# A change to a kernel

A Trainium2 kernel in Tile for eight cores. Each change is traced through the code before it is run; then its result is given, and at the end why.

## The inputs

From the reference program:

~~~python
D_MODEL = 1024
BATCH = 1
SEQ = 1024
DEPTH = 2
GRID_W = 64
CTX_LEN = 256
N_MIXERS = 4
ATT_HEADS = 8
ATT_DK = 64
ATT_DV = 2 * ATT_DK
ATT_QK_WIDTH = ATT_HEADS * 2 * ATT_DK
ATT_WIDTH = ATT_HEADS * ATT_DV
Q_BLOCK = 128
ROPE_BASE = 10000.0
CONF_WIDTH = D_MODEL
CONF_KW = 31
SC_WIDTH = D_MODEL
SC_KW = 3
POOL_WIDTH = D_MODEL
POOL_WINDOWS = (2, 4, 8, 16)
POOL_GROUP = POOL_WIDTH // len(POOL_WINDOWS)
DEEPNORM_ALPHA = (2 * DEPTH) ** 0.25
DEEPNORM_BETA = (8 * DEPTH) ** -0.25
LN_EPS = 1e-5
kernel_name = "hybrid_interleaved_diffusion_block"
_drawn_inputs = setup_float32
def setup_float32(seed: int = 0) -> dict:
    key = jax.random.key(0)
    ks = iter(jax.random.split(key, 64))
    nrm = lambda shape, s: jax.random.normal(next(ks), shape, jnp.float32) * s
    nA, nB, nC, nD = (_layers_of_kind(k) for k in range(N_MIXERS))
    D = D_MODEL
    return {
        "x": nrm((BATCH, SEQ, D), 1.0),
        "c": nrm((BATCH, D), 1.0),
        "ctx": nrm((BATCH, CTX_LEN, D), 1.0),
        "c_ctx": nrm((D,), 1.0),
        "mod_w": nrm((DEPTH, D, 3 * D), D ** -0.5),
        "mod_b": nrm((DEPTH, 3 * D), 0.02),
        "ln_g": 1.0 + nrm((DEPTH, D), 0.05),
        "ln_b": nrm((DEPTH, D), 0.02),
        "attn_w_in": nrm((nA, D, 2 * ATT_QK_WIDTH + 2 * ATT_WIDTH), D ** -0.5),
        "attn_w_out": nrm((nA, ATT_WIDTH, D), ATT_WIDTH ** -0.5 * DEEPNORM_BETA),
        "attn_lambda_q1": nrm((nA, ATT_DK), 0.1),
        "attn_lambda_k1": nrm((nA, ATT_DK), 0.1),
        "attn_lambda_q2": nrm((nA, ATT_DK), 0.1),
        "attn_lambda_k2": nrm((nA, ATT_DK), 0.1),
        "attn_subln_g": 1.0 + nrm((nA, ATT_DV), 0.05),
        "conf_w_in": nrm((nB, D, 3 * CONF_WIDTH), D ** -0.5),
        "conf_dw_w": nrm((nB, CONF_KW, CONF_WIDTH), CONF_KW ** -0.5),
        "conf_dw_b": nrm((nB, CONF_WIDTH), 0.02),
        "conf_ln_g": 1.0 + nrm((nB, CONF_WIDTH), 0.05),
        "conf_ln_b": nrm((nB, CONF_WIDTH), 0.02),
        "conf_w_out": nrm((nB, CONF_WIDTH, D), CONF_WIDTH ** -0.5 * DEEPNORM_BETA),
        "sc_w_in": nrm((nC, D, 4 * SC_WIDTH), D ** -0.5),
        "sc_conv_w": nrm((nC, SC_KW, SC_WIDTH), SC_KW ** -0.5),
        "sc_w_out": nrm((nC, SC_WIDTH, D), SC_WIDTH ** -0.5 * DEEPNORM_BETA),
        "pool_w_in": nrm((nD, D, 2 * POOL_WIDTH), D ** -0.5),
        "pool_w_group": nrm((nD, len(POOL_WINDOWS), POOL_GROUP, POOL_GROUP), POOL_GROUP ** -0.5),
        "pool_scale": 1.0 + nrm((nD, POOL_WIDTH), 0.1),
        "pool_w_out": nrm((nD, POOL_WIDTH, D), POOL_WIDTH ** -0.5 * DEEPNORM_BETA),
    }
def setup_float32(seed=0):
    import zlib
    import numpy as np
    out = dict(_drawn_inputs(seed))
    spreads = {}
    factors = {'mod_b': 5.643,
     'attn_lambda_q1': 200.0,
     'attn_lambda_q2': 45.952,
     'attn_lambda_k2': 23.464,
     'attn_subln_g': 8.0,
     'conf_dw_b': 8.0,
     'conf_ln_g': 8.0,
     'conf_ln_b': 29.984}
    for name, (base, spread) in spreads.items():
        noise = np.random.default_rng([zlib.crc32(name.encode()), seed]).standard_normal(out[name].shape)
        drawn = base * np.exp(spread * noise) if base else spread * noise
        out[name] = __import__('jax').numpy.asarray(drawn.astype(out[name].dtype))
    for name, factor in factors.items():
        out[name] = (out[name] * factor).astype(out[name].dtype)
    return out
def setup_inputs():
    return {k: jnp.asarray(v).astype(jnp.bfloat16) for k, v in setup_float32(0).items()}
~~~

## The kernel

This version passes the check below.

~~~python
import math
import numpy as np
import ml_dtypes
import concourse.bass as bass
from concourse import mybir
from concourse.libnrt import logical_to_physical_core_id, get_dma_mask_from_physical
BF = mybir.dt.bfloat16
F32 = mybir.dt.float32
AF = mybir.ActivationFunctionType
OP = mybir.AluOpType
AX = mybir.AxisListType
G = [list(range(8))]
W8 = ("core_a", "core_b", "hbm")
ALPHA = math.sqrt(2.0)
EPS = 1e-5
def input_shard_spec():
    return {
        "x": (None, W8, None),
        "ctx": (None, W8, None),
        "mod_w": (None, None, W8),
        "mod_b": (None, W8),
        "conf_dw_w": (None, None, W8),
        "conf_dw_b": (None, W8),
    }
def _consts():
    bf = ml_dtypes.bfloat16
    t = np.arange(1024)
    inv = 1.0 / (10000.0 ** (np.arange(0, 32, 2, dtype=np.float32) / 32))
    ar = (t // 64)[:, None] * inv[None]
    ac = (t % 64)[:, None] * inv[None]
    ang = np.concatenate([ar, ar, ac, ac], -1).astype(np.float32)
    cos = np.concatenate([np.cos(ang).T] * 2, 0)
    sin = np.concatenate([np.sin(ang).T] * 2, 0)
    rm = np.zeros((128, 128), np.float32)
    for b in range(0, 128, 32):
        for i in range(16):
            rm[b + 16 + i, b + i] = -1.0
            rm[b + i, b + 16 + i] = 1.0
    e4 = np.zeros((128, 32), np.float32)
    for p in range(128):
        e4[p, p % 32] = 1.0
    msk = np.zeros((128, 4), np.float32)
    sel = np.zeros((128, 8), np.float32)
    for p in range(31):
        msk[p, p % 4] = 0.5
        sel[p, p // 4] = 1.0
    cb = np.concatenate([np.eye(128), rm, e4, msk, sel, np.ones((128, 128))], 1).astype(bf)
    cf = np.concatenate([np.eye(128), np.ones((128, 128))], 1).astype(np.float32)
    return cb, cf, cos.astype(bf), sin.astype(bf)
def kernel(tc, ins, outs):
    nc = tc.nc
    out = outs[0]
    pid = nc.partition_id()
    cbn, cfn, cosn, sinn = _consts()
    d_cb = nc.inline_tensor(cbn, "k_cb")
    d_cf = nc.inline_tensor(cfn, "k_cf")
    d_cos = nc.inline_tensor(cosn, "k_cos")
    d_sin = nc.inline_tensor(sinn, "k_sin")
    with tc.sbuf_pool(name="sb", bufs=1) as sb, tc.sbuf_pool(name="wk", bufs=2) as wk, \
            tc.psum_pool(name="ps", bufs=1) as pp, \
            tc.manual_schedule(engines={mybir.EngineType.PE, mybir.EngineType.DVE, mybir.EngineType.Activation}):
        def S(shape, dt, name, tag=None):
            return sb.tile(shape, dt, name=name, tag=tag or name)
        def big():
            return pp.tile([128, 1024], F32, name="big", tag="big", bufs=2)
        def av(name):
            return pp.tile([128, 512], F32, name=name, tag="av", bufs=3)
        def misc(shape, dt):
            return pp.tile(shape, dt, name="misc", tag="misc", bufs=1)
        ld = nc.sync.dma_start
        xo = S([128, 1024], BF, "xo")
        co = S([32, 1024], BF, "co")
        crow = S([16, 128], BF, "crow")
        cb = S([128, 428], BF, "cb")
        cf = S([128, 256], F32, "cf")
        warm = S([128, 512], BF, "warm")
        nc.vector.memset(warm[:], 0.0)
        mw0 = S([128, 8, 384], BF, "mw0", "mw")
        mb = S([1, 2, 384], BF, "mb")
        nc.scalar.dma_start(out=crow[0:8, :], in_=ins["c"].rearrange("o (k p) -> (o k) p", p=128))
        nc.scalar.dma_start(out=crow[8:16, :], in_=ins["c_ctx"].rearrange("(k p) -> k p", p=128))
        ld(out=xo[:], in_=ins["x"][0])
        ld(out=cb[:], in_=d_cb[:])
        ld(out=co[:], in_=ins["ctx"][0])
        ld(out=mw0[:], in_=ins["mod_w"][0].rearrange("(k p) n -> p k n", p=128))
        ld(out=mb[:], in_=ins["mod_b"].rearrange("(o l) n -> o l n", o=1))
        wact = S([1, 1], F32, "wact")
        nc.scalar.activation(wact[:], warm[0:1, 0:1], AF.Tanh)
        def fill(n):
            fp_ = pp.tile([128, 512], F32, name="fill", tag="misc", bufs=1)
            for _ in range(n):
                nc.tensor.matmul(fp_[:], lhsT=warm[:, 0:128], rhs=warm[:], start=True, stop=True)
        fill(5)
        wi = ins["attn_w_in"][0].rearrange("(k p) n -> p k n", p=128)
        wvz = S([128, 8, 256], BF, "wvz")
        wa = [S([128, 8, 128], BF, f"wa{j}") for j in range(2)]
        ld(out=wa[0][:], in_=wi[:, :, bass.ds(pid * 128, 128)])
        ident = cb[:, 0:128]
        rm = cb[:, 128:256]
        e4 = cb[:, 256:288]
        msk = cb[0:32, 288:292]
        sel = cb[0:32, 292:300]
        onesb = cb[:, 300:428]
        identf = cf[:, 0:128]
        onesf = cf[:, 128:256]
        mm = nc.tensor.matmul
        negh = S([128, 1], F32, "negh")
        nc.gpsimd.memset(negh[:], -0.5)
        def tr(o, i, idn):
            mm(o, lhsT=i, rhs=idn, start=True, stop=True, is_transpose=True)
        xT = S([128, 8, 160], BF, "xT")
        def xtr(j):
            tps = pp.tile([128, 2, 160], BF, name="tps", tag="av", bufs=3)
            for i in range(2):
                k = 2 * j + i
                tr(tps[:, i, 0:128], xo[:, 128 * k:128 * k + 128], ident)
                tr(tps[:, i, 128:160], co[:, 128 * k:128 * k + 128], cb[0:32, 0:32])
            nc.vector.tensor_copy(xT[:, 2 * j:2 * j + 2, :], tps[:])
        xtr(0)
        cth = S([16, 128], F32, "cth")
        nc.scalar.activation(cth[:], crow[:], AF.Tanh, scale=0.5)
        csl = S([16, 128], BF, "csl")
        nc.vector.scalar_tensor_tensor(csl[:], cth[:], 1.0, crow[:], op0=OP.add, op1=OP.mult)
        ctp = misc([128, 16], BF)
        tr(ctp[:], csl[:], cb[0:16, 0:16])
        cT = S([128, 2, 8], BF, "cT")
        nc.vector.tensor_scalar_mul(cT[:].rearrange("p a b -> p (a b)"), ctp[:], 0.5)
        xal = S([128, 4, 8, 2, 160], BF, "xal", "xal")
        xall = [xal[:, j] for j in range(4)]
        colev = []
        def modcol(l, mw):
            mps = misc([128, 3, 2], F32)
            for i in range(3):
                cs = slice(128 * i, 128 * i + 128)
                for k in range(8):
                    mm(mps[:, i, :], lhsT=mw[:, k, cs], rhs=cT[:, :, k], start=(i == 0 and k == 0), stop=False, skip_group_check=True)
                mm(mps[:, i, :], lhsT=mb[0:1, l, cs], rhs=onesb[0:1, 0:2], start=False, stop=True, skip_group_check=True)
            col = S([128, 6], F32, f"mcol{l}")
            colev.append(nc.vector.tensor_copy(col[:].rearrange("p (a b) -> p a b", a=3), mps[:]))
            return col
        for j in range(1, 4):
            xtr(j)
        col0 = modcol(0, mw0)
        fill(7)
        mcr = [S([128, 24, 2], F32, f"modc{l}") for l in range(2)]
        with tc.collective(replica_groups=G, shared_outs=[xal[:], mcr[0][:]], sems=5) as cc:
            def agx(j):
                return cc.remote_dma_broadcast_einops(xall[j], xT[:, 2 * j:2 * j + 2, :], remote_sem=cc.sems[j],
                                                      repeat="R p k f -> S p R k f")
            n0 = agx(0)
            nr = cc.remote_dma_broadcast_einops(mcr[0][:].rearrange("p (r i) w -> p r (i w)", i=3), col0[:], remote_sem=cc.sems[4], repeat="R p f -> S p R f")
            fence0 = cc.wait_inc(cc.sems[0], n0, acquire=[xall[0]], block_collective=True)
            n1, n2, n3 = agx(1), agx(2), agx(3)
            cc.wait_inc(cc.sems[4], nr, acquire=[mcr[0][:]])
            cc.wait_inc(cc.sems[1], n1, acquire=[xall[1]])
            cc.wait_inc(cc.sems[2], n2, acquire=[xall[2]])
            fence1 = cc.wait_inc(cc.sems[3], n3, acquire=[xall[3]])
        def after(inst, fence):
            tc.add_manual_dep(inst.ins, fence.ins.name, mybir.DependencyInfo(mybir.DependencyClass.Sync, mybir.DependencyReason.DATA))
        def ldl(fence, **kw):
            after(nc.sync.dma_start(**kw), fence)
        ldl(colev[0], out=wa[1][:], in_=wi[:, :, bass.ds(pid * 128 + 1024, 128)])
        for j in (2, 3):
            ldl(fence1, out=wvz[:, :, 128 * (j - 2):128 * (j - 2) + 128], in_=wi[:, :, bass.ds(pid * 128 + j * 1024, 128)])
        mw1 = S([128, 8, 384], BF, "mw1", "mw")
        ldl(fence1, out=mw1[:], in_=ins["mod_w"][1].rearrange("(k p) n -> p k n", p=128))
        cos = S([128, 1024], BF, "cos")
        sin = S([128, 1024], BF, "sin")
        ldl(fence1, out=cos[:], in_=d_cos[:])
        ldl(fence1, out=sin[:], in_=d_sin[:])
        ldl(fence1, out=cf[:], in_=d_cf[:])
        def modcols(l):
            sc = mcr[l]
            nc.vector.tensor_scalar_add(sc[:, 8:16, :], sc[:, 8:16, :], 1.0)
            return sc
        def gate_fold(l, w, mc):
            gc = S([128, 8], F32, f"gatec{l}")
            nc.vector.tensor_scalar_mul(gc[:], mc[:, 16:24, 0], (0.25 if l else 1.0) / ALPHA)
            gd = S([128, 8, 128], BF, f"gated{l}", "gated")
            for k in range(8):
                nc.vector.tensor_scalar_mul(gd[:, k, :], ident, gc[:, k:k + 1])
            gr = S([128, 1024], BF, f"gater{l}", "gater")
            for h in range(2):
                ps = misc([128, 512], F32)
                mm(ps[:], lhsT=onesb, rhs=gd[:, 4 * h:4 * h + 4, :].rearrange("p a b -> p (a b)"), start=True, stop=True)
                nc.vector.tensor_copy(gr[:, 512 * h:512 * h + 512], ps[:])
            if w is None:
                return gr
            for k in range(8):
                nc.vector.tensor_mul(w[:, k, :], w[:, k, :], gr[:])
        mc0 = modcols(0)
        hx = [S([128, 1024], BF, f"hx{k}") for k in range(8)]
        hc = [S([128, 256], BF, f"hc{k}") for k in range(8)]
        for k in range(8):
            xa = xall[k // 2]
            nc.vector.tensor_scalar(hx[k][:].rearrange("p (r f) -> p r f", r=8), xa[:, :, k % 2, 0:128],
                                    mc0[:, 8 + k, 0:1], mc0[:, k, 0:1], op0=OP.mult, op1=OP.add)
            nc.scalar.activation(hc[k][:].rearrange("p (r f) -> p r f", r=8), xa[:, :, k % 2, 128:160], AF.Identity,
                                 scale=mc0[:, 8 + k, 1:2], bias=mc0[:, k, 1:2])
        qps, kps, kcps = big(), big(), av("kcps")
        for kk in (range(0, 2), range(2, 4), range(4, 6), range(6, 8)):
            for ps, w in ((qps, wa[0]), (kps, wa[1])):
                for k in kk:
                    for h in range(2):
                        mm(ps[:, 512 * h:512 * h + 512], lhsT=w[:, k, :], rhs=hx[k][:, 512 * h:512 * h + 512],
                           start=(k == 0), stop=(k == 7))
            for k in kk:
                mm(kcps[:, 0:256], lhsT=wa[1][:, k, :], rhs=hc[k][:], start=(k == 0), stop=(k == 7))
        qz = [[S([128, 512], BF, f"q{m}{h}") for h in range(2)] for m in range(2)]
        for h in range(2):
            nc.gpsimd.memset(qz[0][h][64:128, :], 0.0)
            nc.gpsimd.memset(qz[1][h][0:64, :], 0.0)
        lq = S([64, 4], BF, "lq")
        for j, n in enumerate(["attn_lambda_q1", "attn_lambda_k1", "attn_lambda_q2", "attn_lambda_k2"]):
            ldl(fence1, out=lq[:, j:j + 1], in_=ins[n].rearrange("o p -> p o"))
        sg = S([128, 128], BF, "sg")
        ldl(fence1, out=sg[:], in_=ins["attn_subln_g"][0].partition_broadcast(128))
        vrow = S([33, 128], BF, "vrow")
        ldl(fence1, out=vrow[0:8, :], in_=ins["conf_ln_g"].rearrange("o (k p) -> (o k) p", p=128))
        ldl(fence1, out=vrow[8:16, :], in_=ins["conf_ln_b"].rearrange("o (k p) -> (o k) p", p=128))
        ldl(fence1, out=vrow[16:24, :], in_=ins["ln_g"][0:1].rearrange("o (k p) -> (o k) p", p=128))
        ldl(fence1, out=vrow[24:32, :], in_=ins["ln_b"][0:1].rearrange("o (k p) -> (o k) p", p=128))
        ldl(fence1, out=vrow[32:33, :], in_=ins["conf_dw_b"][:])
        wcr = S([32, 128], BF, "wcr")
        nc.vector.memset(wcr[:], 0.0)
        ldl(fence1, out=wcr[0:31, :], in_=ins["conf_dw_w"][0])
        wo = S([128, 8, 1024], BF, "wo")
        ldl(fence1, out=wo[:], in_=ins["attn_w_out"][0].rearrange("(k p) n -> p k n", p=128))
        rq_ps = {}
        kTs = [S([128, 512], BF, "kT0"), S([128, 512], BF, "kT1"), S([128, 256], BF, "kTc")]
        qbs = {}
        def evac(which, h):
            qb = wk.tile([128, 512], BF, name="qb", bufs=4)
            nc.scalar.copy(qb[:], (qps if which == "q" else kps)[:, 512 * h:512 * h + 512])
            qbs[which, h] = qb
        def rope(which, h, ps):
            sl = slice(512 * h, 512 * h + 512)
            qb = qbs[which, h]
            mm(ps[:], lhsT=rm, rhs=qb[:], start=True, stop=True)
            t1 = wk.tile([128, 512], BF, name="t1")
            t2 = wk.tile([128, 512], BF, name="t2")
            nc.vector.tensor_mul(t1[:], qb[:], cos[:, sl])
            nc.vector.tensor_mul(t2[:], ps[:], sin[:, sl])
            if which == "q":
                nc.vector.tensor_add(qz[0][h][0:64, :], t1[0:64, :], t2[0:64, :])
                nc.vector.tensor_add(qz[1][h][64:128, :], t1[64:128, :], t2[64:128, :])
            else:
                nc.vector.tensor_add(kTs[h][:], t1[:], t2[:])
        vts = [S([128, 2, 129], BF, f"vt{p}") for p in range(5)]
        for p in range(5):
            nc.gpsimd.memset(vts[p][:, :, 128:129], 1.0)
        gz = S([128, 8, 128], F32, "gz")
        sg4 = S([128, 128], F32, "sg4")
        def vz(p, ps):
            for i in range(2):
                t = 2 * p + i
                for k in range(8):
                    mm(ps[:, 256 * i:256 * i + 256], lhsT=hx[k][:, 128 * t:128 * t + 128], rhs=wvz[:, k, :],
                       start=(k == 0), stop=(k == 7))
            pv = ps[:].rearrange("p (a b) -> p a b", a=2)
            th = wk.tile([128, 2, 128], F32, name="th")
            nc.scalar.activation(th[:], pv[:, :, 128:256], AF.Tanh, scale=0.5)
            nc.vector.tensor_copy(vts[p][:, :, 0:128], pv[:, :, 0:128])
            nc.vector.scalar_tensor_tensor(gz[:, 2 * p:2 * p + 2, :], th[:], 1.0, pv[:, :, 128:256],
                                           op0=OP.add, op1=OP.mult)
            nc.gpsimd.tensor_tensor(out=gz[:, 2 * p:2 * p + 2, :], in0=gz[:, 2 * p:2 * p + 2, :],
                                    in1=sg4[:].unsqueeze(1).to_broadcast([128, 2, 128]), op=OP.mult)
        def vctx():
            ps = misc([128, 512], F32)
            for i in range(2):
                for k in range(8):
                    mm(ps[:, 128 * i:128 * i + 128], lhsT=hc[k][:, 128 * i:128 * i + 128], rhs=wvz[:, k, 0:128],
                       start=(k == 0), stop=(k == 7))
            nc.vector.tensor_copy(vts[4][:, :, 0:128], ps[:, 0:256].rearrange("p (a b) -> p a b", a=2))
        wc = []
        rowb = []
        W = {}
        def rsqrt_(dst, var, eps):
            n = dst.shape[1]
            ve = wk.tile([128, 4], F32, name="ve")
            nc.vector.tensor_scalar_add(ve[:, 0:n], var, eps)
            nc.gpsimd.tensor_tensor(out=dst, in0=ve[:, 0:n], in1=negh[:].to_broadcast([128, n]), op=OP.pow)
        def prep_mod1():
            col1 = modcol(1, mw1)
            with tc.collective(replica_groups=G, shared_outs=[mcr[1][:]], sems=1) as cc:
                n = cc.remote_dma_broadcast_einops(mcr[1][:].rearrange("p (r i) w -> p r (i w)", i=3), col1[:],
                                                   remote_sem=cc.sems[0], repeat="R p f -> S p R f")
                fence2 = cc.wait_inc(cc.sems[0], n, acquire=[mcr[1][:]])
            wci = ins["conf_w_in"][0].rearrange("(k p) n -> p k n", p=128)
            for k in range(8):
                w = S([128, 3072], BF, f"wc{k}")
                ldl(fence2, out=w[:], in_=wci[:, k, :])
                wc.append(w)
            for nm in ("ln_g", "ln_b"):
                t = S([128, 1024], BF, f"{nm}0")
                ldl(fence2, out=t[:], in_=ins[nm][0].partition_broadcast(128))
                rowb.append(t)
            W["fence2"] = fence2
        def load_wco():
            wco = S([128, 8, 1024], BF, "wco", "xal")
            ldl(W["fence2"], out=wco[:], in_=ins["conf_w_out"][0].rearrange("(k p) n -> p k n", p=128))
            W["wco"] = wco
        evac("q", 0)
        evac("k", 0)
        evac("q", 1)
        evac("k", 1)
        nc.scalar.copy(kTs[2][:], kcps[:, 0:256])
        nc.vector.tensor_scalar_mul(sg4[:], sg[:], 0.4)
        vz(0, av("vz"))
        rope("q", 0, av("rq"))
        rope("k", 0, av("rq"))
        vz(1, av("vz"))
        def prep_lambda():
            lpf = S([64, 2], F32, "lpf")
            nc.vector.tensor_mul(lpf[:, 0:1], lq[:, 0:1], lq[:, 1:2])
            nc.vector.tensor_mul(lpf[:, 1:2], lq[:, 2:3], lq[:, 3:4])
            lps = misc([128, 2], F32)
            mm(lps[:], lhsT=onesf[0:64, :], rhs=lpf[:], start=True, stop=True)
            le = S([128, 2], F32, "le")
            nc.scalar.activation(le[:], lps[:], AF.Exp)
            nlam = S([128, 1], F32, "nlam")
            nc.vector.scalar_tensor_tensor(nlam[:], le[:, 1:2], -0.2, le[:, 0:1], op0=OP.add, op1=OP.subtract)
            W["nlam"] = nlam
        def prep_vec():
            mc1 = modcols(1)
            vps = misc([128, 33], BF)
            tr(vps[:], vrow[:], cb[0:33, 0:33])
            vcol = S([128, 33], F32, "vcol")
            nc.vector.tensor_copy(vcol[:], vps[:])
            acol = S([128, 8], F32, "acol")
            bcol = S([128, 8], F32, "bcol")
            nc.vector.tensor_mul(acol[:], vcol[:, 16:24], mc1[:, 8:16, 0])
            nc.vector.tensor_mul(bcol[:], vcol[:, 24:32], mc1[:, 8:16, 0])
            nc.vector.tensor_add(bcol[:], bcol[:], mc1[:, 0:8, 0])
            W["mc1"], W["vcol"], W["acol"], W["bcol"] = mc1, vcol, acol, bcol
        def prep_conv():
            wrep = S([32, 4, 4, 32], BF, "wrep")
            nc.gpsimd.tensor_tensor(out=wrep[:], in0=wcr[:].rearrange("p (g c) -> p g c", g=4).unsqueeze(2).to_broadcast([32, 4, 4, 32]),
                                    in1=msk.unsqueeze(1).unsqueeze(3).to_broadcast([32, 4, 4, 32]), op=OP.mult)
            wps = misc([128, 32], F32)
            for g in range(4):
                mm(wps[:, 8 * g:8 * g + 8], lhsT=wrep[:, g].rearrange("p s c -> p (s c)"), rhs=sel, start=True, stop=True)
            wcol = S([128, 32], BF, "wcol")
            nc.vector.tensor_copy(wcol[:], wps[:])
            w4 = S([128, 32, 32], BF, "w4")
            nc.gpsimd.tensor_tensor(out=w4[:], in0=wcol[:].unsqueeze(2).to_broadcast([128, 32, 32]),
                                    in1=e4.unsqueeze(1).to_broadcast([128, 32, 32]), op=OP.mult)
            u4 = S([128, 4, 1056], BF, "u4", "mw")
            nc.gpsimd.memset(u4[:, :, 0:16], 0.0)
            nc.gpsimd.memset(u4[:, :, 1036:1056], 0.0)
            W["w4"], W["u4"] = w4, u4
        def gfold(l, key, ks):
            def f():
                w = wo if l == 0 else W["wco"]
                for k in ks:
                    nc.vector.tensor_mul(w[:, k, :], w[:, k, :], W[key][:])
            return f
        def post0():
            tp = misc([128, 4, 128], BF)
            for i in range(4):
                tr(tp[:, i, :], ys[i][:], ident)
            nc.vector.tensor_copy(yT[:, 0:4, :], tp[:])
        ys = [S([128, 128], BF, f"ys{i}") for i in range(4)]
        hooks = {(0, 0): lambda: rope("k", 1, misc([128, 512], F32)), (0, 1): lambda: vz(2, misc([128, 512], F32)),
                 (0, 2): prep_mod1, (0, 3): lambda: vz(3, misc([128, 512], F32)), (0, 4): lambda: (vctx(), load_wco()),
                 (0, 5): lambda: rope("q", 1, misc([128, 512], F32)), (0, 6): prep_lambda,
                 (0, 7): lambda: W.update(gr0=gate_fold(0, None, mc0)), (0, 8): prep_conv,
                 (1, 2): post0, (1, 3): gfold(0, "gr0", (0, 1)), (1, 4): gfold(0, "gr0", (2, 3)), (1, 5): gfold(0, "gr0", (4, 5)),
                 (1, 6): gfold(0, "gr0", (6, 7)), (1, 7): prep_vec, (1, 8): lambda: W.update(gr1=gate_fold(1, None, W["mc1"]))}
        yT = S([128, 8, 128], BF, "yT")
        for qh in range(2):
            qs = slice(512 * qh, 512 * qh + 512)
            accs = [av(f"acc{b}") for b in range(3)]
            def slot(i):
                return accs[i // 3][:, 129 * (i % 3):129 * (i % 3) + 129]
            pts = {}
            def score(kt):
                sp = big()
                ks = slice(128 * (kt % 4), 128 * (kt % 4) + 128)
                kt_ = kTs[kt // 4]
                mm(sp[:, 0:512], lhsT=kt_[:, ks], rhs=qz[0][qh][:], start=True, stop=True)
                mm(sp[:, 512:1024], lhsT=kt_[:, ks], rhs=qz[1][qh][:], start=True, stop=True)
                p = wk.tile([128, 1024], BF, name="pexp", bufs=4)
                nc.scalar.activation(p[:], sp[:], AF.Exp, scale=0.125)
                pts[kt] = p
            score(0)
            for kt in range(10):
                if kt < 9:
                    score(kt + 1)
                if (qh, kt) in hooks:
                    hooks[qh, kt]()
                p = pts[kt]
                for i in range(8):
                    mm(slot(i), lhsT=p[:, 512 * (i % 2) + 128 * (i // 2):512 * (i % 2) + 128 * (i // 2) + 128],
                       rhs=vts[kt // 2][:, kt % 2, :], start=(kt == 0 and i % 3 == 0), stop=(kt == 9), skip_group_check=True)
            if qh == 0:
                asb = S([128, 9, 129], F32, "asb")
                for b in range(3):
                    nb = 3 if b < 2 else 2
                    (nc.scalar.copy if b == 1 else nc.vector.tensor_copy)(
                        asb[:, 3 * b:3 * b + nb, :], accs[b][:, 0:129 * nb].rearrange("p (a c) -> p a c", c=129))
                def slot(i):
                    return asb[:, i, :]
            lr = S([128, 8], F32, f"lr{qh}")
            for b in range(3):
                nb = 3 if b < 2 else 2
                src = asb[:, 3 * b:3 * b + nb, :] if qh == 0 else accs[b][:, 0:129 * nb].rearrange("p (a c) -> p a c", c=129)
                nc.vector.reciprocal(lr[:, 3 * b:3 * b + nb], src[:, :, 128])
            lm = S([128, 4], F32, f"lm{qh}")
            nc.vector.tensor_scalar_mul(lm[:], lr[:].rearrange("p (a b) -> p a b", b=2)[:, :, 1], W["nlam"][:])
            o = S([128, 4, 128], F32, f"o{qh}")
            ss = S([128, 4], F32, f"ss{qh}")
            rs = S([128, 4], F32, f"rs{qh}")
            t0s = []
            for i in range(4):
                t0 = wk.tile([128, 128], F32, name="t0", bufs=4)
                if qh == 0:
                    nc.vector.tensor_scalar_mul(t0[:], slot(2 * i)[:, 0:128], lr[:, 2 * i:2 * i + 1])
                else:
                    nc.scalar.activation(t0[:], slot(2 * i)[:, 0:128], AF.Copy, scale=lr[:, 2 * i:2 * i + 1])
                t0s.append(t0)
            if qh == 1:
                fill(12)
            for pr in range(2):
                for i in (2 * pr, 2 * pr + 1):
                    nc.vector.scalar_tensor_tensor(o[:, i, :], slot(2 * i + 1)[:, 0:128], lm[:, i:i + 1], t0s[i][:],
                                                   op0=OP.mult, op1=OP.add)
                for i in (2 * pr, 2 * pr + 1):
                    jk = wk.tile([128, 128], F32, name="jk")
                    nc.vector.scalar_tensor_tensor(jk[:], o[:, i, :], 1.0 / 128, o[:, i, :], op0=OP.mult, op1=OP.mult,
                                                   accum_out=ss[:, i:i + 1])
                rsqrt_(rs[:, 2 * pr:2 * pr + 2], ss[:, 2 * pr:2 * pr + 2], EPS)
            if qh == 0:
                for i in range(4):
                    nc.vector.scalar_tensor_tensor(ys[i][:], o[:, i, :], rs[:, i:i + 1], gz[:, i, :], op0=OP.mult, op1=OP.mult)
            else:
                tp = misc([128, 4, 128], BF)
                for i in range(4):
                    y = wk.tile([128, 128], BF, name="y")
                    nc.vector.scalar_tensor_tensor(y[:], o[:, i, :], rs[:, i:i + 1], gz[:, 4 + i, :], op0=OP.mult, op1=OP.mult)
                    tr(tp[:, i, :], y[:], ident)
                nc.vector.tensor_copy(yT[:, 4:8, :], tp[:])
        yA = S([128, 8, 128], BF, "yA", "xT")
        with tc.collective(replica_groups=G, shared_outs=[yA[:]], sems=1) as cc:
            n = cc.remote_dma_broadcast_einops(yA[:], yT[:], remote_sem=cc.sems[0], rearrange="R p S f -> S p R f")
            fence3 = cc.wait_inc(cc.sems[0], n, acquire=[yA[:]])
        vcol, acol, bcol, w4, u4 = W["vcol"], W["acol"], W["bcol"], W["w4"], W["u4"]
        g0r, b0r = rowb
        g1r = S([128, 1024], BF, "ln_g1", "cos")
        b1r = S([128, 1024], BF, "ln_b1", "sin")
        ldl(fence3, out=g1r[:], in_=ins["ln_g"][1].partition_broadcast(128))
        ldl(fence3, out=b1r[:], in_=ins["ln_b"][1].partition_broadcast(128))
        wco = W["wco"]
        gfold(1, "gr1", range(6))()
        xps = [av("xp0"), av("xp1")]
        for h in range(2):
            mm(xps[h][:], lhsT=ident, rhs=xo[:, 512 * h:512 * h + 512], start=True, stop=False)
        fill(3)
        st0 = S([128, 2, 6], F32, "st0")
        for h in range(2):
            for k in range(8):
                mm(xps[h][:], lhsT=yA[:, k, :], rhs=wo[:, k, 512 * h:512 * h + 512], start=False, stop=(k == 7))
            nc.vector.bn_stats(st0[:, h, :], xps[h][:])
        fill(7)
        mv0 = S([128, 2], F32, "mv0")
        nc.vector.bn_aggr(mv0[:], st0[:])
        nmu0 = S([128, 1], F32, "nmu0")
        rst0 = S([128, 1], F32, "rst0")
        rsqrt_(rst0[:], mv0[:, 1:2], EPS / (ALPHA * ALPHA))
        nc.vector.tensor_scalar_mul(nmu0[:], mv0[:, 0:1], -1.0)
        xc = [S([128, 512], BF, f"xc{h}", f"wa{h}") for h in range(2)]
        nc.scalar.activation(xc[0][:], xps[0][:], AF.Identity, bias=nmu0[:])
        nc.vector.tensor_scalar(xc[1][:], xps[1][:], mv0[:, 0:1], None, op0=OP.subtract)
        dg0 = S([128, 128], BF, "dg0")
        nc.vector.tensor_scalar_mul(dg0[:], ident, rst0[:])
        h1 = [S([128, 128], BF, f"h1_{k}") for k in range(8)]
        tps2 = [big(), big()]
        for k in range(8):
            mm(tps2[k % 2][:, 128 * (k // 2):128 * (k // 2) + 128], lhsT=xc[k // 4][:, 128 * (k % 4):128 * (k % 4) + 128],
               rhs=dg0[:], start=(k < 2), stop=True, skip_group_check=True)
        for k in range(8):
            src = tps2[k % 2][:, 128 * (k // 2):128 * (k // 2) + 128]
            if k % 2:
                nc.scalar.activation(h1[k][:], src, AF.Identity, scale=acol[:, k:k + 1], bias=bcol[:, k:k + 1])
            else:
                nc.vector.tensor_scalar(h1[k][:], src, acol[:, k:k + 1], bcol[:, k:k + 1], op0=OP.mult, op1=OP.add)
        gfold(1, "gr1", (6, 7))()
        x1 = S([128, 1024], BF, "x1", "hx1")
        for h in range(2):
            nc.scalar.activation(x1[:, 512 * h:512 * h + 512], xc[h][:], AF.Copy, scale=rst0[:])
        nc.gpsimd.tensor_tensor(out=x1[:], in0=x1[:], in1=g0r[:], op=OP.mult)
        nc.gpsimd.tensor_tensor(out=x1[:], in0=x1[:], in1=b0r[:], op=OP.add)
        uT = S([128, 8, 128], BF, "uT", "hx2")
        for j in range(2):
            ga = av("ga")
            gg = av("gg")
            for dst, base in ((gg, 1024), (ga, 0)):
                for i in range(4):
                    c0 = base + 128 * (4 * j + i)
                    for k in range(8):
                        mm(dst[:, 128 * i:128 * i + 128], lhsT=wc[k][:, c0:c0 + 128], rhs=h1[k][:], start=(k == 0), stop=(k == 7))
            th = wk.tile([128, 512], F32, name="thg", tag="th")
            nc.scalar.activation(th[:], gg[:], AF.Tanh, scale=0.5)
            nc.vector.scalar_tensor_tensor(uT[:, 4 * j:4 * j + 4, :].rearrange("p a b -> p (a b)"), th[:], 1.0, ga[:],
                                           op0=OP.add, op1=OP.mult)
        with tc.collective(replica_groups=G, shared_outs=[u4[:]], sems=1) as cc:
            n = 0
            for s in range(4):
                dst = u4[32 * s:32 * s + 32, :, 15 - s:15 - s + 1024].rearrange("c g (R f) -> c g R f", R=8)
                n += cc.remote_dma_broadcast_einops(dst, uT[:], remote_sem=cc.sems[0],
                                                    rearrange="R (g c) S f -> S c g R f", sizes={"g": 4})
            cc.wait_inc(cc.sems[0], n, acquire=[u4[:]])
        zs = S([128, 8, 128], BF, "zs", "hx3")
        for j in range(2):
            gg = av("zz")
            for i in range(4):
                c0 = 2048 + 128 * (4 * j + i)
                for k in range(8):
                    mm(gg[:, 128 * i:128 * i + 128], lhsT=wc[k][:, c0:c0 + 128], rhs=h1[k][:], start=(k == 0), stop=(k == 7))
            th = wk.tile([128, 512], F32, name="thz", tag="th")
            nc.scalar.activation(th[:], gg[:], AF.Tanh, scale=0.5)
            nc.vector.scalar_tensor_tensor(zs[:, 4 * j:4 * j + 4, :].rearrange("p a b -> p (a b)"), th[:], 1.0, gg[:],
                                           op0=OP.add, op1=OP.mult)
        cv = S([128, 8, 128], BF, "cv", "hx4")
        for h in range(2):
            cps = av("conv")
            if h == 0:
                sq = S([128, 8, 128], BF, "sq", "hx6")
            for j in range(8):
                for g in range(4):
                    mm(cps[32 * g:32 * g + 32, :], lhsT=w4[:, 8 * g + j, :], rhs=u4[:, g, 512 * h + 4 * j:512 * h + 4 * j + 512],
                       start=(j == 0), stop=(j == 7), tile_position=(0, 32 * g), skip_group_check=True)
            hs = slice(4 * h, 4 * h + 4)
            nc.scalar.activation(cv[:, hs, :].rearrange("p a b -> p (a b)"), cps[:], AF.Identity, bias=vcol[:, 32:33])
            nc.vector.tensor_mul(sq[:, hs, :], cv[:, hs, :], cv[:, hs, :])
        fill(4)
        stp = misc([128, 8, 2], F32)
        for k in range(8):
            for a, src in enumerate((cv, sq)):
                mm(stp[:, k, a:a + 1], lhsT=src[:, k, :], rhs=onesb[:, 0:1], start=(k == 0 and a == 0), stop=True,
                   skip_group_check=True)
        stl = S([128, 8, 2], F32, "stl")
        nc.vector.tensor_copy(stl[:], stp[:])
        fill(5)
        ct = S([128, 8, 128], BF, "ct", "hx5")
        sta = S([128, 8, 2], F32, "sta")
        with tc.collective(replica_groups=G, shared_outs=[ct[:], sta[:]], sems=2) as cc:
            n = cc.remote_dma_broadcast_einops(ct[:], cv[:], remote_sem=cc.sems[0], rearrange="R p S f -> S p R f")
            n2 = cc.remote_dma_broadcast_einops(sta[:], stl[:], remote_sem=cc.sems[1], rearrange="R p S f -> S p R f")
            cc.wait_inc(cc.sems[1], n2, acquire=[sta[:]])
            cc.wait_inc(cc.sems[0], n, acquire=[ct[:]])
        me = S([128, 2], F32, "me")
        nc.vector.tensor_reduce(me[:], sta[:].rearrange("p r a -> p a r"), axis=AX.X, op=OP.add)
        nm2 = S([128, 1], F32, "nm2")
        nc.vector.scalar_tensor_tensor(nm2[:], me[:, 0:1], -1.0 / 1024 / 1024, me[:, 0:1], op0=OP.mult, op1=OP.mult)
        va = S([128, 1], F32, "va")
        nc.vector.scalar_tensor_tensor(va[:], me[:, 1:2], 1.0 / 1024, nm2[:], op0=OP.mult, op1=OP.add)
        rst = S([128, 2], F32, "rst")
        rsqrt_(rst[:, 0:1], va[:], EPS)
        nc.vector.scalar_tensor_tensor(rst[:, 1:2], me[:, 0:1], -1.0 / 1024, rst[:, 0:1], op0=OP.mult, op1=OP.mult)
        bps = misc([128, 256], F32)
        for a in range(2):
            mm(bps[:, 128 * a:128 * a + 128], lhsT=rst[:, a:a + 1].to_broadcast([128, 128]), rhs=identf, start=(a == 0),
               stop=True, skip_group_check=True)
        bst = S([128, 2, 128], BF, "bst")
        nc.vector.tensor_copy(bst[:].rearrange("p a b -> p (a b)"), bps[:])
        y2 = S([128, 8, 128], BF, "y2", "hx7")
        n1 = S([128, 8, 128], BF, "n1", "wvz")
        thv = S([128, 8, 128], F32, "thv", "gz")
        fps = [av("fp0"), av("fp1")]
        for h in range(2):
            mm(fps[h][:], lhsT=ident, rhs=x1[:, 512 * h:512 * h + 512], start=True, stop=False)
        fill(6)
        for h in range(2):
            sl = slice(4 * h, 4 * h + 4)
            nc.vector.tensor_mul(n1[:, sl, :], ct[:, sl, :], bst[:, 0:1, :].to_broadcast([128, 4, 128]))
            nc.vector.tensor_add(n1[:, sl, :], n1[:, sl, :], bst[:, 1:2, :].to_broadcast([128, 4, 128]))
            for k in range(4 * h, 4 * h + 4):
                nc.vector.tensor_scalar(n1[:, k, :], n1[:, k, :], vcol[:, k:k + 1], vcol[:, 8 + k:9 + k], op0=OP.mult, op1=OP.add)
            nc.scalar.activation(thv[:, sl, :], n1[:, sl, :], AF.Tanh, scale=0.5)
            t3 = wk.tile([128, 4, 128], BF, name="t3")
            nc.vector.tensor_mul(t3[:], n1[:, sl, :], zs[:, sl, :])
            nc.vector.scalar_tensor_tensor(y2[:, sl, :], thv[:, sl, :], 1.0, t3[:], op0=OP.add, op1=OP.mult)
        for kk in (range(4), range(4, 8)):
            for h in range(2):
                sl = slice(512 * h, 512 * h + 512)
                for k in kk:
                    mm(fps[h][:], lhsT=y2[:, k, :], rhs=wco[:, k, sl], start=False, stop=(k == 7))
        st1 = S([128, 2, 6], F32, "st1")
        for h in range(2):
            nc.vector.bn_stats(st1[:, h, :], fps[h][:])
        mv1 = S([128, 2], F32, "mv1")
        nc.vector.bn_aggr(mv1[:], st1[:])
        rst1 = S([128, 1], F32, "rst1")
        rsqrt_(rst1[:], mv1[:, 1:2], EPS / (ALPHA * ALPHA))
        xf = S([128, 1024], BF, "xf", "asb")
        tf = S([128, 512], F32, "tf", "hx2")
        nc.vector.scalar_tensor_tensor(tf[:], fps[0][:], mv1[:, 0:1], g1r[:, 0:512], op0=OP.subtract, op1=OP.mult)
        nmr1 = S([128, 1], F32, "nmr1")
        nc.vector.scalar_tensor_tensor(nmr1[:], mv1[:, 0:1], -1.0, rst1[:], op0=OP.mult, op1=OP.mult)
        nc.vector.scalar_tensor_tensor(xf[:, 0:512], tf[:], rst1[:], b1r[:, 0:512], op0=OP.mult, op1=OP.add)
        xh = S([128, 512], BF, "xh", "hx3")
        nc.scalar.activation(xh[:], fps[1][:], AF.Identity, scale=rst1[:], bias=nmr1[:])
        nc.vector.tensor_mul(xh[:], xh[:], g1r[:, 512:1024])
        nc.vector.tensor_add(xf[:, 512:1024], xh[:], b1r[:, 512:1024])
        NP = 4
        CW = 1024 // NP
        with tc.collective(replica_groups=G, shared_outs=[wo[:]], sems=NP) as cc:
            for arm in tc.SwitchCoreId([mybir.EngineType.Pool], n=128):
                me_ = arm.logical % 8
                base = arm.logical - me_
                ph = logical_to_physical_core_id(base)
                msk_ = get_dma_mask_from_physical(int(arm), ph)
                if me_ == 0:
                    cc.wait_entry_barrier(synchronizes=[wo[:]])
                    tot = sum(bin(get_dma_mask_from_physical(logical_to_physical_core_id(base + r), ph)).count("1")
                              for r in range(1, 8))
                    for i in range(NP):
                        cc.wait_inc(cc.sems[i], tot, acquire=[wo[:, :, CW * i:CW * i + CW]])
                else:
                    for i in range(NP):
                        cs = slice(CW * i, CW * i + CW)
                        cc.remote_dma(wo[:, me_, cs], xf[:, cs], remote_sem=cc.sems[i], pid=ph % 8,
                                      routing_id=arm.pa.rid, dma_engine_mask=msk_)
        nc.scalar.dma_start(out=out[0, 0:128, :], in_=xf[:])
        for i in range(NP):
            cs = slice(CW * i, CW * i + CW)
            nc.sync.dma_start(out=out[0, 128:1024, cs].rearrange("(r p) f -> p r f", p=128), in_=wo[:, 1:8, cs])
~~~

## The check

Each version is built for the chip and then run in the instruction-level simulator with its race detector on. The run must end, and the outputs must be finite and agree with the reference within bounds. A version can fail by a data race, a semaphore race, a deadlock, NaN or inf, wrong values, a read of memory that it has not written, or a refusal by the build. The simulator fills memory that was never written with NaN and refuses most reads of bytes that still belong to an earlier tile. Tile gives a tile its slot at its first write; tiles of one tag take their slots in the order in which the code first writes them, while other ready work may be reordered; a deadlock over slots is found when the kernel is built.

## Change 1, to the kernel above

~~~diff
--- before.py
+++ after.py
@@ -65,7 +65,10 @@
             return pp.tile([128, 1024], F32, name="big", tag="big", bufs=2)
         def av(name):
             return pp.tile([128, 512], F32, name=name, tag="av", bufs=3)
+        pre = [True]
         def misc(shape, dt):
+            if pre[0]:
+                return pp.tile(shape, dt, name="avm", tag="av", bufs=3)
             return pp.tile(shape, dt, name="misc", tag="misc", bufs=1)
         ld = nc.sync.dma_start
         xo = S([128, 1024], BF, "xo")
@@ -134,14 +137,15 @@
                 cs = slice(128 * i, 128 * i + 128)
                 for k in range(8):
                     mm(mps[:, i, :], lhsT=mw[:, k, cs], rhs=cT[:, :, k], start=(i == 0 and k == 0), stop=False, skip_group_check=True)
-                mm(mps[:, i, :], lhsT=mb[0:1, l, cs], rhs=onesb[0:1, 0:2], start=False, stop=True, skip_group_check=True)
+                lastmm = mm(mps[:, i, :], lhsT=mb[0:1, l, cs], rhs=onesb[0:1, 0:2], start=False, stop=True, skip_group_check=True)
             col = S([128, 6], F32, f"mcol{l}")
-            colev.append(nc.vector.tensor_copy(col[:].rearrange("p (a b) -> p a b", a=3), mps[:]))
+            colev.append(lastmm)
+            nc.vector.tensor_copy(col[:].rearrange("p (a b) -> p a b", a=3), mps[:])
             return col
         for j in range(1, 4):
             xtr(j)
         col0 = modcol(0, mw0)
-        fill(7)
+        fill(4)
         mcr = [S([128, 24, 2], F32, f"modc{l}") for l in range(2)]
         with tc.collective(replica_groups=G, shared_outs=[xal[:], mcr[0][:]], sems=5) as cc:
             def agx(j):
@@ -149,9 +153,9 @@
                                                       repeat="R p k f -> S p R k f")
             n0 = agx(0)
             nr = cc.remote_dma_broadcast_einops(mcr[0][:].rearrange("p (r i) w -> p r (i w)", i=3), col0[:], remote_sem=cc.sems[4], repeat="R p f -> S p R f")
-            fence0 = cc.wait_inc(cc.sems[0], n0, acquire=[xall[0]], block_collective=True)
+            cc.wait_inc(cc.sems[4], nr, acquire=[mcr[0][:]], block_collective=True)
             n1, n2, n3 = agx(1), agx(2), agx(3)
-            cc.wait_inc(cc.sems[4], nr, acquire=[mcr[0][:]])
+            fence0 = cc.wait_inc(cc.sems[0], n0, acquire=[xall[0]])
             cc.wait_inc(cc.sems[1], n1, acquire=[xall[1]])
             cc.wait_inc(cc.sems[2], n2, acquire=[xall[2]])
             fence1 = cc.wait_inc(cc.sems[3], n3, acquire=[xall[3]])
@@ -286,6 +290,9 @@
                 n = cc.remote_dma_broadcast_einops(mcr[1][:].rearrange("p (r i) w -> p r (i w)", i=3), col1[:],
                                                    remote_sem=cc.sems[0], repeat="R p f -> S p R f")
                 fence2 = cc.wait_inc(cc.sems[0], n, acquire=[mcr[1][:]])
+            wco = S([128, 8, 1024], BF, "wco", "xal")
+            ldl(fence2, out=wco[:], in_=ins["conf_w_out"][0].rearrange("(k p) n -> p k n", p=128))
+            W["wco"] = wco
             wci = ins["conf_w_in"][0].rearrange("(k p) n -> p k n", p=128)
             for k in range(8):
                 w = S([128, 3072], BF, f"wc{k}")
@@ -296,20 +303,12 @@
                 ldl(fence2, out=t[:], in_=ins[nm][0].partition_broadcast(128))
                 rowb.append(t)
             W["fence2"] = fence2
-        def load_wco():
-            wco = S([128, 8, 1024], BF, "wco", "xal")
-            ldl(W["fence2"], out=wco[:], in_=ins["conf_w_out"][0].rearrange("(k p) n -> p k n", p=128))
-            W["wco"] = wco
         evac("q", 0)
         evac("k", 0)
         evac("q", 1)
         evac("k", 1)
         nc.scalar.copy(kTs[2][:], kcps[:, 0:256])
         nc.vector.tensor_scalar_mul(sg4[:], sg[:], 0.4)
-        vz(0, av("vz"))
-        rope("q", 0, av("rq"))
-        rope("k", 0, av("rq"))
-        vz(1, av("vz"))
         def prep_lambda():
             lpf = S([64, 2], F32, "lpf")
             nc.vector.tensor_mul(lpf[:, 0:1], lq[:, 0:1], lq[:, 1:2])
@@ -361,12 +360,25 @@
                 tr(tp[:, i, :], ys[i][:], ident)
             nc.vector.tensor_copy(yT[:, 0:4, :], tp[:])
         ys = [S([128, 128], BF, f"ys{i}") for i in range(4)]
-        hooks = {(0, 0): lambda: rope("k", 1, misc([128, 512], F32)), (0, 1): lambda: vz(2, misc([128, 512], F32)),
-                 (0, 2): prep_mod1, (0, 3): lambda: vz(3, misc([128, 512], F32)), (0, 4): lambda: (vctx(), load_wco()),
-                 (0, 5): lambda: rope("q", 1, misc([128, 512], F32)), (0, 6): prep_lambda,
-                 (0, 7): lambda: W.update(gr0=gate_fold(0, None, mc0)), (0, 8): prep_conv,
-                 (1, 2): post0, (1, 3): gfold(0, "gr0", (0, 1)), (1, 4): gfold(0, "gr0", (2, 3)), (1, 5): gfold(0, "gr0", (4, 5)),
-                 (1, 6): gfold(0, "gr0", (6, 7)), (1, 7): prep_vec, (1, 8): lambda: W.update(gr1=gate_fold(1, None, W["mc1"]))}
+        vz(0, av("vz"))
+        rope("q", 0, av("rq"))
+        rope("k", 0, av("rq"))
+        vz(1, av("vz"))
+        prep_mod1()
+        rope("k", 1, av("rq"))
+        vz(2, av("vz"))
+        rope("q", 1, av("rq"))
+        prep_lambda()
+        prep_conv()
+        vz(3, av("vz"))
+        W["gr0"] = gate_fold(0, None, mc0)
+        vctx()
+        pre[0] = False
+        hooks = {(0, 3): gfold(0, "gr0", (0,)), (0, 4): gfold(0, "gr0", (1,)), (0, 5): gfold(0, "gr0", (2,)),
+                 (0, 6): gfold(0, "gr0", (3,)), (0, 7): prep_vec, (0, 8): gfold(0, "gr0", (4,)),
+                 (1, 1): gfold(0, "gr0", (5,)), (1, 3): post0, (1, 4): gfold(0, "gr0", (6, 7)),
+                 (1, 5): lambda: W.update(gr1=gate_fold(1, None, W["mc1"])),
+                 (1, 6): gfold(1, "gr1", (0,)), (1, 7): gfold(1, "gr1", (1,)), (1, 8): gfold(1, "gr1", (2,))}
         yT = S([128, 8, 128], BF, "yT")
         for qh in range(2):
             qs = slice(512 * qh, 512 * qh + 512)
@@ -451,7 +463,7 @@
         ldl(fence3, out=g1r[:], in_=ins["ln_g"][1].partition_broadcast(128))
         ldl(fence3, out=b1r[:], in_=ins["ln_b"][1].partition_broadcast(128))
         wco = W["wco"]
-        gfold(1, "gr1", range(6))()
+        gfold(1, "gr1", (3, 4, 5, 6, 7))()
         xps = [av("xp0"), av("xp1")]
         for h in range(2):
             mm(xps[h][:], lhsT=ident, rhs=xo[:, 512 * h:512 * h + 512], start=True, stop=False)
@@ -484,7 +496,6 @@
                 nc.scalar.activation(h1[k][:], src, AF.Identity, scale=acol[:, k:k + 1], bias=bcol[:, k:k + 1])
             else:
                 nc.vector.tensor_scalar(h1[k][:], src, acol[:, k:k + 1], bcol[:, k:k + 1], op0=OP.mult, op1=OP.add)
-        gfold(1, "gr1", (6, 7))()
         x1 = S([128, 1024], BF, "x1", "hx1")
         for h in range(2):
             nc.scalar.activation(x1[:, 512 * h:512 * h + 512], xc[h][:], AF.Copy, scale=rst0[:])
~~~

### Trace

1. The hunks, in order.
 - `misc` returns a tile of tag `av` (3 bufs) while `pre[0]` is true, otherwise tag `misc` (1 buf).
 - `modcol` appends its last matmul, not the DVE copy, to `colev`.
 - `fill(7)` becomes `fill(4)`.
 - In the first collective, the wait on `sems[4]` moves ahead of `agx(1..3)` and takes `block_collective=True`. The wait on `sems[0]` moves behind them and loses it.
 - The `wco` load (tag `xal`) moves into `prep_mod1`, and `load_wco` goes.
 - `vz`, `rope`, `prep_mod1`, `prep_lambda`, `prep_conv`, `gate_fold(0)` and `vctx` run before attention, and then `pre[0] = False`.
 - The hooks are rewritten with `gfold`, `prep_vec`, `post0` and `gate_fold(1)`.
 - The later `gfold(1)` calls become one over 3 to 7.

2. PSUM space: `big` is 2 x 4 KiB (four banks), `av` three banks, `misc` one, so eight in total. The redirected tiles are `[128,16]` BF, `[128,3,2]` F32, `[128,2]` F32, `[128,32]` F32 and `[128,512]` F32. Each fits 2 KiB per partition, so `av` does not grow.

3. Can the longer `av` chain block itself? All its first writers are PE instructions, and PE follows written order under `tc.manual_schedule`.
 - The first trips are tps0, ctp and tps1 in slots 0, 1 and 2. The next are tps2, tps3 and mps0, each needing one earlier DVE evacuation. DVE writes them in the matching order: `xT` copy, `csl`, `cT`, three `xT` copies, `col`.
 - `csl` waits for ACT's `cth`, which only needs `crow`.
 - `kcps` follows, released by `nc.scalar.copy(kTs[2][:], kcps[:, 0:256])`.
 - The middle is vz0, rq, rq, vz1, mps1, rq, vz2, rq, lps, wps, vz3, two `gate_fold` tiles and vctx. Each reader is written right after its producer and before the third later `av` tile.
 - Then comes `accs`, in each `qh` three tiles held through ten `kt` trips. No `av` tile may be requested meanwhile. `pre[0] = False` stands before the `qh` loop, and the hooks do not call `av`, so none is.

4. Does the `misc` bank cycle still work in the loop? Its users are vps at (0,7), tp at (1,3), two `ps` at (1,5), then `fill(12)` and the final `tp`. Each earlier tile is evacuated by the DVE copy written directly after its matmuls. `fill` has no reader, so its tile ends with its matmuls.

5. Do the accumulation bits survive the bank change? In `modcol`, `start=(i == 0 and k == 0)` clears the whole bank once. Columns of i=1 and i=2 then find clear bits, overwrite, and add. The Trainium skill on PSUM says `first_mm` clears bits, not data, over the bank and written quadrants, so residue of an earlier `tps` does no harm. In `prep_conv` four starts share one bank, but each group is one matmul. In `vctx` and `vz` the second group starts after the first is complete, and its data stays. This closes.

6. Does the collective still end? Every core issues `agx(0)` and the `mcr[0]` broadcast first, and only then waits on `sems[4]`. That broadcast needs `col0`, which needs `mw0`, `mb` and `cT`, all local. No core's sending of `nr` depends on a peer's `agx(1..3)`, so there is no cycle. `sems[0]` counts only `n0`, `sems[4]` only `nr`, and `sems[1..3]` one broadcast each, so no wait can be met by foreign increments. `fence0` is not used afterwards. `xall[0]` is still acquired before `hx` reads it.

7. `ldl(colev[0], out=wa[1][:], ...)` now takes a matmul as fence. `after` reads `fence.ins.name`, so `matmul` must return an instruction handle; the printed lines do not show its return, though the other builders' returns are used this way. The edge only delays a load into `wa[1]`, whose readers depend on the load itself. `mps` is read by the copy under Tile's own dependency.

8. `prep_mod1` before attention: is `mw1` there, and can Pool block?
 - `mw1` shares tag `mw` with `mw0`, whose last readers are `modcol(0)`'s matmuls; its load waits for `fence1`.
 - The send needs `col1`. Ahead of it, PE and DVE need vz0, the ropes and vz1, which require no Pool work behind this collective.
 - Later Pool work (vz2's `gz`, `wrep`) may wait for peers, but each peer sends `col1` without needing that work. PE waiting on `wrep` therefore adds no cycle.

9. `u4` takes tag `mw` after `mw1`. `prep_conv` is called after `prep_mod1`, so `mw1`'s last read is written before `u4`'s first write. `wcr` is memset and loaded before `wrep` reads it; `msk`, `sel` and `e4` come from `cb`.

10. `wco` in tag `xal`: 8 x 1024 x 2 = 16384 bytes against 20480 for `xal`, so no growth. The last `xal` readers are the `hx` and `hc` instructions, written before `prep_mod1`; none depends on `wco`. `W["wco"]` is set there, before `gfold(1, ...)` at (1,6). The load now precedes the `wc` loads, and all of them wait only for `fence2`.

11. The rope and vz inputs: `qb` has 4 bufs and four evacuations, and each rope uses its own `qbs` entry. `t1`, `t2` and `th` have 2 bufs, read by the DVE instructions that follow. The operands are unchanged PSUM tiles read by ACT and DVE, and the `gz` product on Pool reads SBUF only. `kTs[1]` and both `qz` halves are now written before the first score, and `vts[2..4]` before the first use.

12. `big`: `qps` and `kps` hold both slots until the four evacuations, which are written before `score(0)`. No tile in the new prelude uses `big`.

13. Does every `wo` row get its gate once? (0,3) to (0,6) do 0, 1, 2, 3; (0,8) does 4; (1,1) does 5; (1,4) does 6 and 7. For `wco`: (1,6) to (1,8) do 0, 1, 2, then `(3, 4, 5, 6, 7)`. Each set is eight rows with no repetition, and both end before `wo` and `wco` feed their matmuls.

14. `gater` and `gated` have one slot each. `gr0`'s last reader is at (1,4), and `gr1` is first written at (1,5). Does DVE meet the new write ahead of the old read? No: the hooks run in `kt` order. `gd0` is read by PE in the prelude, long before `gd1`.

15. Names: `W["mc1"]` is set by `prep_vec` at (0,7) and read at (1,5). `mcr[1]` is acquired before `modcols(1)`. `nlam` is set before the loop's end reads it, and `rowb` gets two tiles in `prep_mod1`. `post0` at (1,3) reads `ys`, written at the end of `qh == 0`, and `yT` exists before the loop. `yT[:, 0:4]` is complete before the `yA` broadcast.

16. A DVE stall at (0,3) on the `wo` load is only a wait: that load depends on `fence1` alone. `fill(4)` only shortens a block whose results are unread.

17. Weighing: the riskiest new access is `accs` claiming all three `av` slots while `misc` could also map there; `pre[0] = False` before the loop closes it. Next is `gr1` reusing `gr0`'s slot, closed by the last `gr0` read at (1,4). The handle returned by `matmul` remains unprinted but ordinary. No race, cycle or value change is found, so the forecast is a pass.

Verdict before the run: it passes the check (chance of passing: 85 in 100).

### Result

The version passed the check.

## Why change 1 passed

A near version deadlocked:

~~~text
concourse.bass_interp.DeadlockException: Deadlock detected!
Tile gater1_743 (needed by I-746, InstTensorCopy from kernel.py::190) is waiting for a slot of tag 'gater' of pool 'sb' (bufs=1); all of that tag's slots are held by gater0_575.
Tile misc_747 (needed by I-748, InstMatmult from kernel.py::189) is waiting for a slot of tag 'misc' (without tag= or offset=, a tile's tag is its name) of pool 'ps' (bufs=1); all of that tag's slots are held by misc_744.
If the tiles on a line above must be live at the same time, raise bufs= for their tag or give some of them another tag.
[cut]
~~~

From that version to this one:

~~~diff
--- before.py
+++ after.py
@@ -375,17 +375,9 @@
         vctx()
         pre[0] = False
-        hooks = {(0, 7): prep_vec, (0, 8): lambda: W.update(gr1=gate_fold(1, None, W["mc1"])),
-                 (1, 3): post0}
-        for i in range(8):
-            hooks[1, i + 1 if i < 2 else i + 2] = gfold(0, "gr0", (i,))
-        for i in range(4):
-            hooks[0, 3 + i] = gfold(0, "gr0", (i,))
-        hooks[1, 1] = gfold(0, "gr0", (4, 5))
-        hooks[1, 4] = gfold(0, "gr0", (6, 7))
-        for i in range(4):
-            hooks[1, 5 + i] = gfold(1, "gr1", (i,))
-        hooks.pop((1, 2), None)
-        hooks.pop((1, 9), None)
-        hooks[0, 7] = prep_vec
+        hooks = {(0, 3): gfold(0, "gr0", (0,)), (0, 4): gfold(0, "gr0", (1,)), (0, 5): gfold(0, "gr0", (2,)),
+                 (0, 6): gfold(0, "gr0", (3,)), (0, 7): prep_vec, (0, 8): gfold(0, "gr0", (4,)),
+                 (1, 1): gfold(0, "gr0", (5,)), (1, 3): post0, (1, 4): gfold(0, "gr0", (6, 7)),
+                 (1, 5): lambda: W.update(gr1=gate_fold(1, None, W["mc1"])),
+                 (1, 6): gfold(1, "gr1", (0,)), (1, 7): gfold(1, "gr1", (1,)), (1, 8): gfold(1, "gr1", (2,))}
         yT = S([128, 8, 128], BF, "yT")
         for qh in range(2):
@@ -472,5 +464,5 @@
         ldl(fence3, out=b1r[:], in_=ins["ln_b"][1].partition_broadcast(128))
         wco = W["wco"]
-        gfold(1, "gr1", (4, 5, 6, 7))()
+        gfold(1, "gr1", (3, 4, 5, 6, 7))()
         xps = [av("xp0"), av("xp1")]
         for h in range(2):
~~~

The place where this could most easily break is tag `gater`. `gr = S([128, 1024], BF, f"gater{l}", "gater")` gives `gater0` and `gater1` one slot, because pool `sb` has `bufs=1`. Every read of `gr0` must therefore be written before the first write of `gr1`, as DVE is under `tc.manual_schedule`.

In this version the last read of `gr0` is `(1, 4): gfold(0, "gr0", (6, 7))`, and `gr1` begins at `(1, 5)`.

The near version put `gate_fold(1, None, W["mc1"])` at `(0, 8)` but left `hooks[1, 1] = gfold(0, "gr0", (4, 5))` and `hooks[1, 4] = gfold(0, "gr0", (6, 7))` behind it. Its message says that I-746, the copy into `gater1_743`, waits for the slot held by `gater0_575`. The later `gr0` multiplies that would free the slot stand behind that copy on DVE. I-748 waits for `misc_744`; likely this is the second half's matmul waiting for the first half's PSUM tile, which I-746 was to evacuate.

The rule comes from the message and the code: a tag's slot frees only after the old tile's accesses, and an in-order engine cannot reach accesses written behind the waiting write.

On a chip. No chip run of this version is shown, and a pass in the simulator leaves that open.

The trace in hindsight. Step 14 decided it: it names the one-slot `gater` tag and the order (1,4) before (1,5).

Step 10 is false in "all of them wait only for `fence2`": the `wco` load also needs the `xal` slot, so it waits for the `hx` and `hc` reads.

In step 8, `fence2` comes from a default `cc.wait_inc`, which by itself executes nothing and holds no engine.

Step 17 ranked `accs` above `gr1`; the near version's run shows that the `gater` slot does deadlock when `gr1` is written ahead of the last `gr0` reads.

The pass settles for the simulator step 7's unprinted `matmul` handle and the reordered `sems[4]` wait.

To carry over. When hooks on an in-order engine are rearranged, list every read of the old tile of a one-slot tag and check that all are written before the new tile's first write.
